# A change to a kernel

A Trainium2 kernel in raw Bass. Each change is traced through the code before it is run; then its result is given, and at the end why.

## The inputs

From the reference program:

~~~python
D_MODEL = 2048
BATCH = 1
SEQ = 512
DEPTH = 1
MIX_WIDTH = D_MODEL
ATTN_WIDTH = MIX_WIDTH // 2
POOL_WIDTH = MIX_WIDTH - ATTN_WIDTH
HEAD_DIM = 64
N_ATTN_HEADS = ATTN_WIDTH // (2 * HEAD_DIM)
ROT_DIM = HEAD_DIM // 4
ROPE_THETA = 500000.0
POOL_WINDOWS = (2, 4, 8, 16)
N_POOL_GROUPS = len(POOL_WINDOWS)
POOL_GROUP = POOL_WIDTH // N_POOL_GROUPS
IN_WIDTH = 4 * ATTN_WIDTH + 2 * POOL_WIDTH
Q_BLOCK = 128
EPS = 1e-6
kernel_name = 'hybrid_diffattn_pool_block'
_drawn_inputs = setup_inputs
def setup_inputs(seed: int = 0) -> dict:
    key = jax.random.key(seed)
    ks = jax.random.split(key, 14)
    nrm = jax.random.normal
    f32 = jnp.float32
    x = nrm(ks[0], (BATCH, SEQ, D_MODEL), f32)
    norm_w = 1.0 + 0.02 * nrm(ks[1], (DEPTH, D_MODEL), f32)
    w_in = nrm(ks[2], (DEPTH, D_MODEL, IN_WIDTH), f32) * D_MODEL ** -0.5
    q_norm_w = 1.0 + 0.02 * nrm(ks[3], (DEPTH, HEAD_DIM), f32)
    k_norm_w = 1.0 + 0.02 * nrm(ks[4], (DEPTH, HEAD_DIM), f32)
    lambda_q1 = 0.1 * nrm(ks[5], (DEPTH, HEAD_DIM), f32)
    lambda_k1 = 0.1 * nrm(ks[6], (DEPTH, HEAD_DIM), f32)
    lambda_q2 = 0.1 * nrm(ks[7], (DEPTH, HEAD_DIM), f32)
    lambda_k2 = 0.1 * nrm(ks[8], (DEPTH, HEAD_DIM), f32)
    subln_w = 1.0 + 0.02 * nrm(ks[9], (DEPTH, 2 * HEAD_DIM), f32)
    w_pool = nrm(ks[10], (DEPTH, N_POOL_GROUPS, POOL_GROUP, POOL_GROUP), f32) * POOL_GROUP ** -0.5
    pool_scale = 1.0 + 0.02 * nrm(ks[11], (DEPTH, POOL_WIDTH), f32)
    w_out = nrm(ks[12], (DEPTH, MIX_WIDTH, D_MODEL), f32) * MIX_WIDTH ** -0.5
    return {'x': x, 'norm_w': norm_w, 'w_in': w_in, 'q_norm_w': q_norm_w, 'k_norm_w': k_norm_w,
            'lambda_q1': lambda_q1, 'lambda_k1': lambda_k1, 'lambda_q2': lambda_q2, 'lambda_k2': lambda_k2,
            'subln_w': subln_w, 'w_pool': w_pool, 'pool_scale': pool_scale, 'w_out': w_out}
def setup_inputs(seed=0):
    import zlib
    import numpy as np
    out = dict(_drawn_inputs(seed))
    spreads = {}
    factors = {'norm_w': 3.41,
     'q_norm_w': 7.305,
     'k_norm_w': 8.0,
     'lambda_q1': 8.0,
     'lambda_q2': 3.2,
     'lambda_k2': 4.922,
     'subln_w': 8.0,
     'pool_scale': 8.0}
    for name, (base, spread) in spreads.items():
        noise = np.random.default_rng([zlib.crc32(name.encode()), seed]).standard_normal(out[name].shape)
        drawn = base * np.exp(spread * noise) if base else spread * noise
        out[name] = __import__('jax').numpy.asarray(drawn.astype(out[name].dtype))
    for name, factor in factors.items():
        out[name] = (out[name] * factor).astype(out[name].dtype)
    return out
~~~

## The kernel

This version passes the check below. Parts that the changes do not touch are left out, as marked.

~~~python
import math
from contextlib import ExitStack
import concourse.bass as bass
from concourse import mybir
F32 = mybir.dt.float32
F32R = mybir.dt.float32r
U8 = mybir.dt.uint8
ALU = mybir.AluOpType
ACT = mybir.ActivationFunctionType
AX_X = mybir.AxisListType.X
P = 128
HEAD_DIM = 64
N_WINDOWS = 4
EPS = 1e-6
LAMBDA_INIT = 0.2
PAD = 8
RAW_SLOTS = 4
W_SLOTS = 4
def hybrid_block(nc, x, x_cols, norm_w, w_in, q_norm_w, k_norm_w, lq1, lk1, lq2, lk2, subln_w, w_pool,
                 pool_scale, w_out, identity, pair_ones, rope_cos, rope_sin, inv_count, out):
    SEQ, D = x.shape
    KT = D // P
    ST = SEQ // P
    A = w_in.shape[1] // 6
    GC = 256
    ROUNDS = A // GC
    UNITS, HALVES = 20, 40
    G_UNITS, G_HALVES = 4, 8
    V_UNITS, V_HALVES = 16, 32
    IN_HALVES = HALVES * (ROUNDS + 1) - G_HALVES
    NC = 512
    KP = KT // 2
    SH = SEQ // 2
    HN = D // 2
    PASSES = 7
    P_HALVES = 2 * KP
    START = 1
    ITEMS = 2 * ST
    SCALE = 1.0 / math.sqrt(HEAD_DIM)
    XW = SEQ + 2 * PAD
    Q, GA, U, GP, K = range(5)
    COLUMNS = (0, 3 * A, 4 * A, 5 * A, A)
    GROUP_BANK = (2, 0, 2, 0, 0)
    V_COLUMN, POOL_BANK = 2 * A, 2
    with ExitStack() as ctx:
        def sb(name, shape, dt=F32):
            return ctx.enter_context(nc.sbuf_tensor(name, shape, dt))
        def sem(name):
            return ctx.enter_context(nc.semaphore(name))
        ARENA = (2 * KT + KT) * SEQ * 4 + RAW_SLOTS * 4096 + 2 * W_SLOTS * 2048 + 3 * 8192 + 2 * 4096 + 2 * 8192 + 21120 + 2 * 2048
# ... lines 51 to 53 left out
        def fixed(name, shape, dt=F32, at=None):
            offset = place[0] if at is None else at
            size = 4
            for n in shape[1:]:
                size *= n
            if at is None:
                place[0] += size
            return nc.alloc_sbuf_tensor_at(name, shape, dt, offset=offset), offset
# ... lines 62 to 94 left out
        gate = sb("gate", [P, 2, SEQ])
# ... lines 96 to 123 left out
        ps = ctx.enter_context(nc.psum_tensor("ps", [P, 8, 512], F32))
        S0, TB, OB = 4, 6, 7
        OUT_BANKS = ((0, 1, 2, 3), (S0, S0 + 1, TB, OB))
        PASS_FRESH = (True, True, True, True, False, True, True)
        PASS_WIDE = (False, True, True, False, True, False, True)
        PASS_LANDED = (0, 16, 16, 16, 32, 16, 48)
        x_turned = mixed[:, :].rearrange("p (k n) -> p k n", k=KT)
        mixed_t = mixed[:, :].rearrange("p (k n) -> p k n", k=KT)
        def block_of(row, col, pair):
            return mixed_t[:, col * KP + 2 * pair:col * KP + 2 * pair + 2, row * SH:(row + 1) * SH]
        def sum_of(pair):
            return form_sum[:, 2 * pair:2 * pair + 2, :]
        def form_fp32(p, pair):
            if p == 0 and pair == KP // 2 - 1:
                return wk(2)[:, :, 0:SH]
            return (block_of(0, 1, pair), block_of(0, 0, pair), sum_of(pair), block_of(0, 1, pair),
                    sum_of(pair), block_of(1, 0, pair), block_of(1, 1, pair))[p]
        def form_pair(split, p, pair):
            at = (p % 2) * (KP // 2) + pair
            return split[:, at, :].rearrange("p (j s) -> p j s", j=2)
        def form_tile(split, p, j, i):
            at = (p % 2) * (KP // 2) + j // 2
            return split[:, at, (j % 2) * SH + i * P:(j % 2) * SH + (i + 1) * P]
        def w_tile(p, j):
            if not PASS_WIDE[p]:
                return tall[:, j, :]
            return raw[:, j, :] if j < RAW_SLOTS else wide_b[:, j - RAW_SLOTS, :]
        def x_part(row, col, b):
            return (x_left, x_right)[col][:, row, b % 2, (b // 2) * NC:(b // 2 + 1) * NC]
        def corner_part(b):
            return corner[:, b % 2, (b // 2) * NC:(b // 2 + 1) * NC]
        eps_diag, ones_f32 = probs[:, 0, :], gate[:, 0, 0:P]
        rstd_line = head_out[0:1, :]
        def wk(i):
            return work[:, i * 2 * XW:(i + 1) * 2 * XW].rearrange("p (c n) -> p c n", c=2)[:, :, PAD:PAD + SEQ]
        def wk_cols(i, a, b):
            return work[:, i * 2 * XW:(i + 1) * 2 * XW].rearrange("p (c n) -> p c n", c=2)[:, :, a:b]
        def twice(t):
            return t[:, :].unsqueeze(1).to_broadcast([P, 2, SEQ])
# ... lines 163 to 170 left out
        sums_raised, gate_ready, pool_gate_ready = sem("sums_raised"), sem("gate_ready"), sem("pool_gate_ready")
# ... lines 172 to 184 left out
        evacuated = sem("evacuated")
# ... lines 186 to 205 left out
        def w_block(row, col, j):
            return w_out_rows[:, row * KP + j, col * HN:(col + 1) * HN]
        def x_block(tensor, row, col):
            return tensor[:, 2 * row:2 * row + 2, col * HN:(col + 1) * HN]
        def w_ring(u):
            part, jp = divmod(u, KP // 2)
            return w_out_rows[:, KP + 2 * jp:KP + 2 * jp + 2, part * NC:(part + 1) * NC]
        def p_halves(p, j, part):
            return IN_HALVES + P_HALVES * p + (part * KP + j if p == 0 else 2 * j + part) + 1
        def form_count(p, pair):
            if p < 2:
                return (7 + p) if pair == KP // 2 - 1 else 3 * p + pair + 1
            return (KP // 2) * p + pair + 1
        def before(m):
            return HALVES - G_HALVES + m
        def v_tile(t, b, part):
            rows = v_all[:, (part * KP + 4 * b) * SEQ:(part * KP + 4 * b + 4) * SEQ].rearrange("p (h n) -> p h n", h=4)
            return rows[:, :, t * P:(t + 1) * P]
        def v_bank(t, b):
            return ps[:, 4 * b + t, :].rearrange("p (h d) -> p h d", h=4)
        def wait_bank(engine, p, b):
            if b % 2 == 0:
                engine.wait_ge(bank_done, 2 * p + b // 2 + 1)
            else:
                engine.wait_ge(w_used, p_halves(p, KP - 1, b // 2))
        block = ctx.enter_context(nc.Block())
        @block.sync
        def _(sp):
            def load_x_cols(n, a, b):
                sp.dma_start(x_turned[:, a:b, :], x_col_tiles[:, a:b, :]).then_inc(x_in[n], 16)
            def load_x_row(t):
                sp.dma_start(x_rows[:, t, :], x_tiles[:, t, :]).then_inc(x_row_in[t], 16)
            def load_v(u):
                b, kp = divmod(u, KP)
                sp.dma_start(raw[:, u % RAW_SLOTS, :].rearrange("p (k n) -> p k n", k=2),
                             w_in_rows[:, 2 * kp:2 * kp + 2, V_COLUMN + b * NC:V_COLUMN + (b + 1) * NC]
                             ).then_inc(raw_in[u % RAW_SLOTS], 16)
            def load_in(g, j, rnd):
                sp.dma_start(raw[:, j, :].rearrange("p (k n) -> p k n", k=4),
                             w_in_rows[:, 4 * j:4 * j + 4, rnd * GC + COLUMNS[g]:rnd * GC + COLUMNS[g] + GC]
                             ).then_inc(raw_in[j], 16)
            def load_ring(u):
                sp.dma_start(raw[:, u % RAW_SLOTS, :].rearrange("p (k n) -> p k n", k=2), w_ring(u)
                             ).then_inc(raw_in[u % RAW_SLOTS], 16)
            def load_wide(j):
                sp.dma_start(w_tile(1, j), w_block(0, 0, j)).then_inc(wide_in[j], 16)
            def load_x(row, col):
                sp.dma_start((x_left, x_right)[col][:, row], x_block(x_tiles, row, col)
                             ).then_inc(x_part_in[2 * row + col], 16)
            def store(row, col):
                sp.dma_start(x_block(out_tiles, row, col), (x_left, x_right)[col][:, row]).then_inc(out_stored, 16)
# ... lines 257 to 272 left out
            for u in range(UNITS):
                sp.wait_ge(w_lo_ready, 2 * u + 2)
                nxt = u + RAW_SLOTS
                if nxt < V_UNITS:
                    load_v(nxt)
                elif nxt < UNITS:
                    load_in(K, nxt - V_UNITS, 0)
                else:
                    load_in(Q, nxt - UNITS, 0)
                if u < 2:
                    load_x_row(2 * u)
                    load_x_row(2 * u + 1)
            def move_k(rnd):
                sp.wait_ge(qk_hi_ready, rnd * 6 + 2)
                sp.dma_start(kh_twice[64:128, 0].bitcast(F32), kh_twice[0:64, 0].bitcast(F32)).then_inc(k_moved, 16)
                sp.dma_start(kh_twice[0:64, 1].bitcast(F32), kh_twice[64:128, 1].bitcast(F32)).then_inc(k_moved, 16)
                sp.wait_ge(k_low_ready, rnd * 2 + 2)
                sp.dma_start(kl_twice[64:128, 0].bitcast(F32), kl_twice[0:64, 0].bitcast(F32)).then_inc(k_moved, 16)
                sp.dma_start(kl_twice[0:64, 1].bitcast(F32), kl_twice[64:128, 1].bitcast(F32)).then_inc(k_moved, 16)
            def move_q(rnd, h):
                sp.wait_ge(q_low_ready, rnd * 4 + 2 * h + 1)
                sp.dma_start(q_stack[64:128, 0, h].bitcast(F32), q_low[0:64, h].bitcast(F32)).then_inc(q_moved[h], 16)
                sp.wait_ge(q_low_ready, rnd * 4 + 2 * h + 2)
                sp.dma_start(q_stack[0:64, 1, h].bitcast(F32), q_low[64:128, h].bitcast(F32)).then_inc(q_moved[h], 16)
            def sp_round(r, last_round=False):
                for unit in range(UNITS - G_UNITS if last_round else UNITS):
                    if unit in (7, 8):
                        move_q(r, unit - 7)
                    sp.wait_ge(w_lo_ready, r * HALVES + before(8) + 2 * unit + 2)
                    g, j = divmod(unit + RAW_SLOTS, G_UNITS)
                    if g < K:
                        load_in(g, j, r)
                    elif last_round:
                        load_ring(j)
                    elif g == K:
                        load_in(K, j, r + 1)
                    else:
                        load_in(Q, j, r + 1)
                    if unit == 6:
                        move_k(r)
            for r in range(ROUNDS - 1):
                sp_round(r)
            sp_round(ROUNDS - 1, last_round=True)
            for u in range(KP):
                sp.wait_ge(w_lo_ready, IN_HALVES + 2 * u + 2)
                if u + RAW_SLOTS < KP:
                    load_ring(u + RAW_SLOTS)
                else:
                    load_wide(u - RAW_SLOTS)
# ... lines 322 to 363 left out
            def add_wide(p, j, row, col):
                pool.wait_ge(w_lo_ready, p_halves(p, j, 1))
                pool.dma_start(w_tile(p, j), w_block(row, col, j), accum_op=ALU.add).then_inc(wide_added[j], 16)
# ... lines 367 to 376 left out
        def _(pe):
# ... lines 378 to 380 left out
            def products(dst, pairs, first, final):
                for i, (lhs, rhs) in enumerate(pairs):
                    last = nc.tensor.matmul(dst, lhs, rhs, start=first and i == 0,
                                            stop=final and i == len(pairs) - 1, skip_group_check=True)
                return last
            def seq_tile(split, k, t):
                return split[:, k, t * P:(t + 1) * P]
# ... lines 388 to 420 left out
            def out_half(h):
# ... lines 422 to 440 left out
                last.then_inc(w_used, 1)
            def pe_round(r, last_round=False):
                for m in range(8, 8 + HALVES):
                    g, hk = divmod(m - 8, G_HALVES)
                    if hk == 0 and g == Q:
                        pe.wait_ge(pool_mixed, r * 2 + START)
                    if hk == 0 and g == GA:
                        pe.wait_ge(qk_normed, r * 3 + 1)
                    if hk == 0 and g == U:
                        pe.wait_ge(qk_normed, r * 3 + 3)
                    if hk == 0 and g == GP:
                        pe.wait_ge(evacuated, r * 3 + 1 + START)
                    if hk == 0 and g == K:
                        pe.wait_ge(evacuated, r * 3 + 3 + START)
                    if last_round and g == K:
                        if hk == 4:
                            pe.wait_ge(pool_mixed, ROUNDS * 2 + START)
                        out_half(2 * hk)
                        out_half(2 * hk + 1)
                    else:
                        in_half(hk, m % W_SLOTS, GROUP_BANK[g], r * HALVES + before(m) + 1)
                    if m in (9, 17):
                        n = int(m == 17)
                        pe.wait_ge(squares_low_ready, r * 4 + n + 1)
                        if n == 0:
                            pe.wait_ge(v_lo_ready, 2 * ST)
                            pe.wait_ge(rstd_ready, r * 4 + START)
                        else:
                            pe.wait_ge(qk_normed, r * 3 + 1)
# ... lines 470 to 474 left out
                    if 0 <= i < ITEMS and not odd:
# ... lines 476 to 478 left out
                        if i == 0:
                            pe.wait_ge(k_moved, r * 64 + 64)
                            pe.wait_ge(rstd_ready, r * 4 + 2 + START)
                        else:
                            pe.wait_ge(exp_done, r * (2 * ITEMS) + 2 * i)
# ... lines 484 to 499 left out
                    if m in (35, 43):
                        h = int(m == 43)
                        pe.wait_ge(at_lo_ready, r * ITEMS + ST * (h + 1))
                        pe.wait_ge(head_normed, r * 2 + h + START)
                        for t in range(ST):
                            hi = v_all[:, (2 * r + h) * SEQ + t * P:(2 * r + h) * SEQ + (t + 1) * P]
# ... lines 506 to 516 left out
                    if m == 39:
                        pe.wait_ge(evacuated, r * 3 + 2 + START)
                        pe.wait_ge(diff_lo_ready, r + 1 + START)
                        pe.wait_ge(wp_lo_ready, r + 1 + START)
                        for c in range(2):
                            for k in range(2):
# ... lines 523 to 539 left out
            pe_round(ROUNDS - 1, last_round=True)
            pe.wait_ge(rstd_ready, ROUNDS * 4 + START)
            pe.wait_ge(exp_done, ROUNDS * (2 * ITEMS))
            pe.wait_ge(head_normed, ROUNDS * 2 + START)
            for h in range(P_HALVES, PASSES * P_HALVES):
                out_half(h)
        @block.scalar
        def _(act):
# ... lines 548 to 552 left out
            def x_high(q):
                act.wait_ge(x_in[q if q < 2 else 1 + q // 2], 16)
                for kk in range(2):
                    k = 2 * q + kk
                    nc.scalar.activation(h_hi[:, k, :], x_turned[:, k, :], ACT.Copy,
                                         scale=nw[:, k:k + 1]).then_inc(h_hi_ready, 1)
            def x_stats(t):
                if t:
                    act.wait_ge(x_squared, t)
                act.wait_ge(x_row_in[t], 16)
                nc.scalar.activation(at_hi[:, :, :].rearrange("p t n -> p (t n)"), x_rows[:, t, :], ACT.Square,
                                     accum_out=x_ss[:, t:t + 1]).then_inc(x_squared, 1)
                if t == ST - 1:
                    act.wait_ge(x_squared, ST)
                    nc.scalar.activation(x_rms[:, :], x_ss[:, :], ACT.Ln, bias=eps_t[:, :],
                                         scale=1.0 / D).then_inc(x_logged, 1)
                    act.wait_ge(x_logged, 1)
                    nc.scalar.activation(x_rms[:, :], x_rms[:, :], ACT.Exp, scale=-0.5).then_inc(x_rms_ready, 1)
            def split_first(n):
                unit, part = divmod(n, 2)
                if part == 0:
                    act.wait_ge(raw_in[unit % RAW_SLOTS], (unit // RAW_SLOTS + 1) * 16)
                if n >= W_SLOTS:
                    act.wait_ge(w_used, n - W_SLOTS + 1)
                nc.scalar.copy(w_hi[:, n % W_SLOTS, :], raw[:, unit % RAW_SLOTS, part * 512:part * 512 + 512]
                               ).then_inc(w_hi_ready, 1)
            def split_high(m, r):
                unit, part = divmod(m, 2)
                if part == 0:
                    act.wait_ge(raw_in[unit % RAW_SLOTS],
                                r * (UNITS // RAW_SLOTS * 16) + (V_UNITS + unit) // RAW_SLOTS * 16 + 16)
                act.wait_ge(w_used, r * HALVES + before(m) - W_SLOTS + 1)
                nc.scalar.copy(w_hi[:, m % W_SLOTS, :], raw[:, unit % RAW_SLOTS, part * 512:part * 512 + 512]
                               ).then_inc(w_hi_ready, 1)
            def v_high(t, b):
                act.wait_ge(x_rstd_ready, 1)
                act.wait_ge(w_used, (b + 1) * KT)
                nc.scalar.activation(v_tile(t, b, 0), v_bank(t, b), ACT.Copy, scale=x_rstd[:, t:t + 1]
                                     ).then_inc(v_hi_ready, 1)
            def log_exp(dst, src, width, bias, count):
                nc.scalar.activation(dst, src, ACT.Ln, bias=bias, scale=1.0 / width).then_inc(log_ready, 1)
                act.wait_ge(log_ready, count)
                nc.scalar.activation(dst, dst, ACT.Exp, scale=-0.5).then_inc(rstd_ready, 1)
            def rstd(dst, src, width, count):
                act.wait_ge(squares_summed, count)
                log_exp(dst, src, width, eps_t[:, :], count)
            def squares(full, high, src):
                nc.scalar.activation(full, src, ACT.Square).then_inc(squares_ready, 1)
                nc.scalar.activation(high, src, ACT.Square).then_inc(squares_ready, 1)
            def form_high(p, pair):
                if p == 0:
                    act.wait_ge(w_used, IN_HALVES - G_HALVES + 2)
                    act.wait_ge(pool_mixed, 2 * pair + 2 + START)
                elif p == 1:
                    act.wait_ge(w_used, IN_HALVES - G_HALVES + 4)
                    act.wait_ge(head_mixed, 2 * pair + 2 + START)
                else:
                    act.wait_ge(w_used, p_halves(p - 2, KP - 1, 1))
                if p == 2:
                    act.wait_ge(form_summed, pair + 1)
                elif p == 3 or p == 4:
                    act.wait_ge(form_summed, KP // 2 + 2 * pair + 2)
                elif p == 5:
                    act.wait_ge(form_summed, 3 * (KP // 2) + pair + 1)
                nc.scalar.copy(form_pair(h_hi, p, pair), form_fp32(p, pair)).then_inc(form_hi_ready, 1)
# ... lines 618 to 632 left out
            def act_round(r, last_round=False):
                for m in range(8, 8 + HALVES):
                    if m in (8, 16):
                        n = m // 8 - 1
                        act.wait_ge(w_used, r * HALVES + before(m))
                        if n == 0:
                            act.wait_ge(pool_mixed, r * 2 + START)
                        squares(wk(3 * n), sq_hi, ps[:, 2 * n:2 * n + 2, :])
                    if m in (10, 18):
# ... lines 642 to 644 left out
                        if n == 0:
                            act.wait_ge(rstd_ready, r * 4 + 1 + START)
                            nc.scalar.activation(wk(1), wk(0), ACT.Square).then_inc(rstd_squared, 1)
                    if m == 17:
                        act.wait_ge(qk_rotated, r * 3 + 1)
                        for c in range(2):
                            rows = slice(64 * c, 64 * c + 64)
                            nc.scalar.copy(kh_twice[rows, c], wk(0)[rows]).then_inc(qk_hi_ready, 1)
                    if m in (19, 21):
                        h = (m - 19) // 2
                        act.wait_ge(qk_rotated, r * 3 + 1 + h + 1)
                        for c in range(2):
                            rows = slice(64 * c, 64 * c + 64)
                            nc.scalar.copy(q_stack[rows, c, h], wk(0)[rows, h]).then_inc(qk_hi_ready, 1)
                    if not last_round or m + 3 < 8 + HALVES - G_HALVES:
                        split_high(m + 3, r)
                    else:
                        split_form_w(m - 37 if m < 41 else 2 * m - 78)
                    if m == 10:
                        act.wait_ge(pool_mixed, r * 2 + START)
                        act.dma_start(wp_raw[:, :].rearrange("p (k n) -> p k n", k=2),
                                      w_pool[:, bass.ds(r * 2, 2), :]).then_inc(wp_in, 16)
                        act.dma_start(inv_cnt[:, :], inv_count[bass.ds(r, 1), :].to_broadcast([P, SEQ])
                                      ).then_inc(inv_in, 16)
# ... lines 669 to 683 left out
                                                     bias=neg_max[:, c:c + 1], scale=SCALE,
                                                     accum_out=row_sum[:, c:c + 1]).then_inc(exp_done, 1)
                    if m == 38:
                        act.wait_ge(diff_ready, r + 1)
                        for h in range(2):
                            act.wait_ge(q_moved[h], r * 32 + 32)
                        nc.scalar.copy(diff_hi, wk(4)).then_inc(diff_hi_ready, 1)
                        act.wait_ge(wp_in, r * 16 + 16)
                        nc.scalar.copy(wp_hi, wp_raw[:, :]).then_inc(wp_hi_ready, 1)
                    if last_round and 35 <= m < 38:
                        form_high(0, m - 35)
                    if m == 40:
                        nc.scalar.preload_act_table(ACT.Silu)
                        act.wait_ge(evacuated, r * 3 + 1 + START)
                        nc.scalar.activation(gate[:, :, :], gate[:, :, :], ACT.Silu).then_inc(gate_ready, 1)
                        act.wait_ge(evacuated, r * 3 + 3 + START)
                        nc.scalar.activation(wk(0), wk(0), ACT.Silu).then_inc(pool_gate_ready, 1)
                        nc.scalar.preload_act_table_set(LN_EXP)
                    if m in (39, 44):
                        h = int(m == 44)
                        act.wait_ge(head_done, r * 2 + h + 1)
                        act.wait_ge(head_mixed, r * 2 + h + START)
                        act.wait_ge(scored, r * ITEMS + ITEMS)
                        squares(head_out[:, :], hsq_hi, ps[:, OB, :])
                    if last_round and 38 <= m < 41:
                        form_high(1, m - 38)
                    if m == 42:
                        rstd(head_out[:, :], ps[:, S0, :], 2 * HEAD_DIM, r * 4 + 3)
                    if last_round and m == 42:
                        form_high(0, KP // 2 - 1)
                    if m == 46:
                        rstd(head_out[:, :], ps[:, TB, :], 2 * HEAD_DIM, r * 4 + 4)
                    if last_round and m == 46:
                        act.wait_ge(head_done, ROUNDS * 2)
                        nc.scalar.copy(mixed[:, (KT - 2) * SEQ:].rearrange("p (c n) -> p c n", c=2), wk(2)
                                       ).then_inc(pool_placed, 1)
                    if last_round and m >= 41:
                        split_form_w(2 * m - 77)
            act.wait_ge(nw_in, 16)
            for q in range(2):
                x_high(q)
                split_first(2 * q)
                split_first(2 * q + 1)
            for n in range(1, HALVES):
                if n % 2 and n <= 11:
                    x_high((n + 3) // 2)
                if n == 8:
                    act.wait_ge(lam_summed, 1)
                    nc.scalar.activation(lam_exp[:, :], lam_sum[:, :], ACT.Exp).then_inc(lam_exped, 1)
                split_first(n + 3)
                if 9 <= n <= 12:
                    x_stats(n - 9)
                if KT < n <= KT + ST:
                    v_high(n - KT - 1, 0)
                if 2 * KT < n <= 2 * KT + ST:
                    v_high(n - 2 * KT - 1, 1)
            with act.Fori(0, ROUNDS - 1) as r:
                act_round(r)
            act_round(ROUNDS - 1, last_round=True)
            form_high(1, KP // 2 - 1)
            for h in range(18, PASSES * P_HALVES):
# ... lines 745 to 753 left out
        def _(dve):
            steps = [0]
            def setup(ins):
                steps[0] += 1
                ins.then_inc(setup_step, 1)
                dve.wait_ge(setup_step, steps[0])
# ... lines 760 to 762 left out
            def x_low(q):
                for kk in range(2):
                    k = 2 * q + kk
                    dve.wait_ge(h_hi_ready, k + 1)
                    nc.vector.scalar_tensor_tensor(
                        out=h_lo[:, k, :], in0=x_turned[:, k, :], scalar=nw[:, k:k + 1],
                        in1=h_hi[:, k, :].bitcast(F32), op0=ALU.mult, op1=ALU.subtract).then_inc(h_lo_ready, 1)
            def split_rest(slot, src, count):
                dve.wait_ge(w_hi_ready, count)
                nc.vector.tensor_tensor(w_lo[:, slot, :], src, w_hi[:, slot, :].bitcast(F32), ALU.subtract
                                        ).then_inc(w_lo_ready, 1)
            def raw_half(n):
                return raw[:, (n // 2) % RAW_SLOTS, (n % 2) * 512:(n % 2) * 512 + 512]
            def split_low(m, r):
                split_rest(m % W_SLOTS, raw_half(m), r * HALVES + before(m) + 1)
            def split_form_low(h):
                p, hj = divmod(h, P_HALVES)
                src = raw_half(h) if p == 0 else w_tile(p, hj // 2)[:, (hj % 2) * 512:(hj % 2) * 512 + 512]
                split_rest(h % W_SLOTS, src, IN_HALVES + h + 1)
            def v_low(t, b):
                dve.wait_ge(v_hi_ready, b * ST + t + 1)
                nc.vector.scalar_tensor_tensor(out=v_tile(t, b, 1), in0=v_bank(t, b), scalar=x_rstd[:, t:t + 1],
                                               in1=v_tile(t, b, 0).bitcast(F32), op0=ALU.mult, op1=ALU.subtract
                                               ).then_inc(v_lo_ready, 1)
            def scale_evac(to, g):
                bank = GROUP_BANK[g]
                return nc.vector.tensor_tensor(to, ps[:, bank:bank + 2, :], twice(rstd_row), ALU.mult)
            def form_low(p, pair):
                dve.wait_ge(form_hi_ready, form_count(p, pair))
                nc.vector.tensor_tensor(form_pair(h_lo, p, pair), form_fp32(p, pair),
                                        form_pair(h_hi, p, pair).bitcast(F32), ALU.subtract
                                        ).then_inc(form_lo_ready, 1)
            def dve_round(r, last_round=False):
                step = [0]
                def chain(ins):
                    step[0] += 1
                    ins.then_inc(dve_step, 1)
                    dve.wait_ge(dve_step, r * STEPS + step[0])
                def k_low(c):
                    rows = slice(64 * c, 64 * c + 64)
                    dve.wait_ge(qk_hi_ready, r * 6 + c + 1)
                    nc.vector.tensor_tensor(kl_twice[rows, c], wk(0)[rows], kh_twice[rows, c].bitcast(F32),
                                            ALU.subtract).then_inc(k_low_ready, 1)
                def q_low_part(h, c):
                    rows = slice(64 * c, 64 * c + 64)
                    dve.wait_ge(qk_hi_ready, r * 6 + 2 + 2 * h + c + 1)
                    nc.vector.tensor_tensor(q_low[rows, h], wk(0)[rows, h], q_stack[rows, c, h].bitcast(F32),
                                            ALU.subtract).then_inc(q_low_ready, 1)
                def q_turn(h):
                    nc.vector.scalar_tensor_tensor(out=wk(0)[:, h], in0=ps[:, 2 + h, :], scalar=qw[:, :],
                                                   in1=wk(3)[:, h], op0=ALU.mult, op1=ALU.mult
                                                   ).then_inc(qk_normed, 1)
                    dve.wait_ge(qk_normed, r * 3 + 1 + h + 1)
                    nc.vector.tensor_tensor(wk(2)[:, h], wk(0)[:, h], cos_t[:, :], ALU.mult)
                    chain(nc.vector.stream_shuffle(wk(1)[:, h], wk(0)[:, h], ROPE_PARTNER))
                    chain(nc.vector.tensor_tensor(wk(1)[:, h], wk(1)[:, h], sin_t[:, :], ALU.mult))
                    nc.vector.tensor_tensor(wk(0)[:, h], wk(2)[:, h], wk(1)[:, h], ALU.add).then_inc(qk_rotated, 1)
                def mix_pool(to):
                    dve.wait_ge(pool_done, r + 1)
                    dve.wait_ge(scale_in, r * 16 + 16)
                    dve.wait_ge(pool_gate_ready, r + 1)
                    for c in range(2):
                        nc.vector.scalar_tensor_tensor(
                            out=to(c), in0=ps[:, POOL_BANK + c, :], scalar=p_scale[:, c:c + 1], in1=wk(0)[:, c, :],
                            op0=ALU.mult, op1=ALU.mult).then_inc(pool_mixed, 1)
                for m in range(8, 8 + HALVES):
# ... lines 829 to 837 left out
                    if m == 24:
                        dve.wait_ge(w_used, r * HALVES + before(24))
                        scale_evac(gate[:, :, :], GA).then_inc(evacuated, 1)
                    if m == 32:
                        dve.wait_ge(w_used, r * HALVES + before(32))
                        scale_evac(wk(0), U).then_inc(evacuated, 1)
                    if m == 40:
                        dve.wait_ge(w_used, r * HALVES + before(40))
                        scale_evac(wk(0), GP).then_inc(evacuated, 1)
                    if m in (9, 17):
                        n = (m - 9) // 8
# ... lines 849 to 868 left out
                    if m == 18:
                        k_low(1)
                        dve.wait_ge(k_low_ready, r * 2 + 2)
                        dve.wait_ge(rstd_ready, r * 4 + 2 + START)
                        q_turn(0)
                    if m == 20:
# ... lines 875 to 879 left out
                    if 1 <= i <= ITEMS and not odd:
                        dve.wait_ge(exp_done, r * (2 * ITEMS) + 2 * i)
                        chain(nc.vector.reciprocal(row_inv[:, :], row_sum[:, :]))
                        nc.vector.tensor_tensor(coef[:, :], row_inv[:, 1:2], neg_lam[:, :], ALU.mult)
                        chain(nc.vector.tensor_scalar(probs[:, 0, :], probs[:, 0, :], row_inv[:, 0:1], None,
                                                      ALU.mult))
                        nc.vector.scalar_tensor_tensor(out=probs[:, 0, :], in0=probs[:, 1, :],
                                                       scalar=coef[:, :], in1=probs[:, 0, :],
                                                       op0=ALU.mult, op1=ALU.add).then_inc(attn_ready, 1)
                    if not last_round or m + 3 < 8 + HALVES - G_HALVES:
                        split_low(m + 3, r)
                    else:
                        split_form_low(m - 37 if m < 41 else 2 * m - 78)
                    if last_round and 35 <= m < 38:
                        form_low(0, m - 35)
                    if m in (40, 45):
                        h = int(m == 45)
                        dve.wait_ge(squares_ready, r * 8 + 2 * h + 6)
                        nc.vector.tensor_tensor(hsq_lo, head_out[:, :], hsq_hi.bitcast(F32), ALU.subtract
                                                ).then_inc(squares_low_ready, 1)
                    if 0 <= i < ITEMS and not odd:
                        dve.wait_ge(scored, r * ITEMS + i + 1)
                        chain(nc.vector.reduce_max(row_max[:, :], ps[:, S0:S0 + 2, :], AX_X))
                        nc.vector.tensor_scalar(neg_max[:, :], row_max[:, :], -SCALE, None, ALU.mult
# ... lines 904 to 911 left out
                    if m == 33:
                        dve.wait_ge(evacuated, r * 3 + 2 + START)
                        chain(nc.vector.tensor_tensor(wk_cols(1, 1, 527), wk_cols(0, 0, 526), wk_cols(0, 1, 527),
                                                      ALU.add))
# ... lines 916 to 926 left out
                        chain(nc.vector.tensor_tensor(wk(4), chosen, twice(inv_cnt), ALU.mult))
                        nc.vector.tensor_tensor(wk(4), wk(4), wk(0), ALU.subtract).then_inc(diff_ready, 1)
                    if m == 38:
                        dve.wait_ge(diff_hi_ready, r + 1)
                        nc.vector.tensor_tensor(diff_lo, wk(4), diff_hi.bitcast(F32), ALU.subtract
                                                ).then_inc(diff_lo_ready, 1)
                        dve.wait_ge(wp_hi_ready, r + 1)
                        nc.vector.tensor_tensor(wp_lo, wp_raw[:, :], wp_hi.bitcast(F32),
                                                ALU.subtract).then_inc(wp_lo_ready, 1)
                    if last_round and 38 <= m < 41:
                        form_low(1, m - 38)
                    if last_round and m == 42:
                        mix_pool(lambda c: wk(2)[:, c, :])
                        form_low(0, KP // 2 - 1)
                    if not last_round and m == 45:
                        dve.wait_ge(head_done, r * 2 + 2)
                        mix_pool(lambda c: mixed[:, bass.ds(r * (2 * SEQ) + (KP + c) * SEQ, SEQ)])
                    if m in (43, 47):
                        h = int(m == 47)
                        dve.wait_ge(rstd_ready, r * 4 + 3 + h + START)
                        dve.wait_ge(gate_ready, r + 1)
                        nc.vector.scalar_tensor_tensor(out=head_out[:, :], in0=ps[:, OB, :], scalar=sw[:, :],
                                                       in1=head_out[:, :], op0=ALU.mult, op1=ALU.mult
                                                       ).then_inc(head_normed, 1)
                        dve.wait_ge(head_normed, r * 2 + h + 1 + START)
                        nc.vector.tensor_tensor(mixed[:, bass.ds(r * (2 * SEQ) + h * SEQ, SEQ)], head_out[:, :],
                                                gate[:, h, :], ALU.mult).then_inc(head_mixed, 1)
                    if last_round and m >= 41:
                        split_form_low(2 * m - 77)
# ... lines 956 to 961 left out
            for n in range(1, HALVES):
# ... lines 963 to 969 left out
                    nc.vector.reduce_sum(lam_sum[:, :], lam_prod[:, :, :], AX_X).then_inc(lam_summed, 1)
                    dve.wait_ge(const_in, CONSTS * 16)
                    setup(nc.vector.tensor_scalar(sw[:, :], sw[:, :], 1.0 - LAMBDA_INIT, None, ALU.mult))
                    setup(nc.vector.tensor_copy(ones_pair_r[:, :], ones_pair[:, :]))
                    setup(nc.vector.memset(ones_all_r[:, :].bitcast(F32), 1.0))
                if n == 10:
                    dve.wait_ge(lam_exped, 1)
                    setup(nc.vector.tensor_tensor(neg_lam[:, :], lam_exp[:, 1:2], lam_exp[:, 0:1], ALU.subtract))
                    setup(nc.vector.tensor_scalar(neg_lam[:, :], neg_lam[:, :], LAMBDA_INIT, None, ALU.subtract))
                if n == 14:
                    dve.wait_ge(x_squared, ST)
                    dve.wait_ge(ident_in, 16)
                    setup(nc.vector.tensor_scalar(x_eps[:, :], x_ss[:, :], HEAD_DIM * EPS / D,
                                                  HEAD_DIM * EPS * EPS, ALU.mult, ALU.add))
                    for t in range(ST):
                        nc.vector.tensor_scalar(eps_diag[:, t * P:(t + 1) * P], ident[:, :], x_eps[:, t:t + 1],
                                                None, ALU.mult).then_inc(eps_diag_ready, 1)
                    dve.wait_ge(eps_diag_ready, ST)
                    dve.wait_ge(x_rms_ready, 1)
# ... lines 989 to 1008 left out
            def form_sum_of(to, left, right):
                nc.vector.tensor_tensor(to, left, right, ALU.subtract).then_inc(form_summed, 1)
            def read_bank(p, b):
                wait_bank(dve, p, b)
                bank = ps[:, OUT_BANKS[p % 2][b], :]
                if p == 0:
                    dve.wait_ge(x_part_in[0], 16)
                    to = x_part(0, 0, b)
                    ins = nc.vector.tensor_tensor(to, bank, to, ALU.add)
                elif p == 1:
                    dve.wait_ge(bank_read, b + 1)
                    to = x_part(0, 0, b)
                    ins = nc.vector.tensor_tensor(to, bank, to, ALU.add)
                elif p == 2:
                    dve.wait_ge(x_part_in[2], 16)
                    to = x_part(1, 0, b)
                    ins = nc.vector.tensor_tensor(to, bank, to, ALU.add)
                elif p == 3:
                    dve.wait_ge(x_part_in[1], 16)
                    to = x_part(0, 1, b)
                    ins = nc.vector.tensor_tensor(to, bank, to, ALU.add)
                elif p == 4:
                    dve.wait_ge(first_copied, b + 1)
                    ins = nc.vector.tensor_tensor(corner_part(b), bank, corner_part(b), ALU.subtract)
                elif p == 5:
                    dve.wait_ge(x_summed, 4 + b + 1)
                    to = x_part(1, 1, b)
                    nc.vector.tensor_tensor(to, to, bank, ALU.subtract).then_inc(x_summed, 1)
                    to = x_part(1, 0, b)
                    ins = nc.vector.tensor_tensor(to, bank, to, ALU.add)
                else:
                    dve.wait_ge(x_summed, 12 + b + 1)
                    to = x_part(1, 0, b)
                    ins = nc.vector.tensor_tensor(to, bank, to, ALU.add)
                ins.then_inc(bank_read, 1)
            def add_corner(row, col, b, op):
                to = x_part(row, col, b)
                nc.vector.tensor_tensor(to, to, corner_part(b), op).then_inc(x_summed, 1)
            form_low(1, KP // 2 - 1)
            for h in range(18, PASSES * P_HALVES):
# ... lines 1049 to 1052 left out
                if p == 1 and hj in (2, 5, 8, 11):
                    pair = (hj - 2) // 3
                    if pair == 0:
                        dve.wait_ge(head_mixed, ROUNDS * 2 + START)
                        dve.wait_ge(pool_placed, 1)
                    form_sum_of(sum_of(pair), block_of(1, 0, pair), block_of(1, 1, pair))
# ... lines 1059 to 1082 left out
                if p == 6 and hj in (2, 3, 4, 5):
                    read_bank(5, hj - 2)
                if p == 6 and hj in (7, 8, 9, 10):
                    dve.wait_ge(bank_read, 20 + hj - 7 + 1)
                    add_corner(1, 0, hj - 7, ALU.subtract)
            for b in range(4):
                read_bank(PASSES - 1, b)
CONSTS = 8
LN_EXP = "natural_log_exp_and_others"
WARM = 22
STEPS = 38
ROPE_PARTNER = list(range(8, 16)) + list(range(0, 8)) + list(range(16, 32))
def kernel(x, norm_w, w_in, q_norm_w, k_norm_w, lambda_q1, lambda_k1, lambda_q2, lambda_k2, subln_w,
           w_pool, pool_scale, w_out):
    import numpy as np
    import concourse.bacc as bacc
    from concourse.bass_utils import run_bass_kernel_spmd
    f = np.float32
    seq, d = x.shape[1], x.shape[2]
    identity = np.eye(P, dtype=f)
    pair_ones = np.kron(np.eye(2, dtype=f), np.ones((HEAD_DIM, HEAD_DIM), f))
    half = HEAD_DIM // 8
    inv_freq = (500000.0 ** (-np.arange(0, 2 * half, 2, dtype=np.float64) / (2 * half))).astype(f)
    ang = np.arange(seq, dtype=f)[None, :] * inv_freq[:, None]
    cos, sin = np.cos(ang.astype(np.float64)).astype(f), np.sin(ang.astype(np.float64)).astype(f)
    rope_cos, rope_sin = np.ones((P, seq), f), np.zeros((P, seq), f)
    for c in (0, HEAD_DIM):
        rope_cos[c:c + half], rope_cos[c + half:c + 2 * half] = cos, cos
        rope_sin[c:c + half], rope_sin[c + half:c + 2 * half] = -sin, sin
    pos = np.arange(seq)
    inv_count = np.stack([1.0 / (np.minimum(pos + w - 1 - w // 2, seq - 1) - np.maximum(pos - w // 2, 0) + 1)
                          for w in (2, 4, 8, 16)]).astype(f)
    tiled = w_pool[0].shape[1] // P
    arrays = {
        "x": x[0], "x_cols": np.transpose(x[0]), "norm_w": np.transpose(np.reshape(norm_w, (-1, P))), "w_in": w_in[0], "q_norm_w": np.reshape(q_norm_w, (-1, 1)),
        "k_norm_w": np.reshape(k_norm_w, (-1, 1)), "lq1": lambda_q1, "lk1": lambda_k1, "lq2": lambda_q2,
        "lk2": lambda_k2, "subln_w": np.reshape(subln_w, (-1, 1)),
        "w_pool": np.reshape(np.transpose(np.reshape(w_pool[0], (-1, P, w_pool.shape[3])), (1, 0, 2)),
                             (P, N_WINDOWS * tiled, w_pool.shape[3])),
        "pool_scale": np.transpose(np.reshape(pool_scale, (-1, P))), "w_out": w_out[0],
        "identity": identity, "pair_ones": pair_ones, "rope_cos": rope_cos, "rope_sin": rope_sin,
        "inv_count": inv_count,
    }
    arrays = {n: np.ascontiguousarray(a) for n, a in arrays.items()}
    nc = bacc.Bacc("TRN2", target_bir_lowering=False, num_devices=1, dynamic_dma_scratch_size=2048)
    args = [nc.dram_tensor(f"in_{n}", a.shape, mybir.dt.from_np(a.dtype), kind="ExternalInput").ap()
            for n, a in arrays.items()]
    out = nc.dram_tensor("out", (seq, d), F32, kind="ExternalOutput").ap()
    hybrid_block(nc, *args, out)
    r = run_bass_kernel_spmd(nc, [{f"in_{n}": a for n, a in arrays.items()}], core_ids=[0])
    return r.results[0]["out"].reshape(1, seq, d)
~~~

## The check

Each version is built for the chip and then run in the instruction-level simulator with its race detector on. The run must end, and the outputs must be finite and agree with the reference within bounds. A version can fail by a data race, a semaphore race, a deadlock, NaN or inf, wrong values, a read of memory that it has not written, or a refusal by the build. The simulator fills memory that was never written with NaN and refuses most reads of bytes that still belong to an earlier tile.

## Change 1, to the kernel above

~~~diff
--- before.py
+++ after.py
@@ -213,8 +213,6 @@
         def p_halves(p, j, part):
             return IN_HALVES + P_HALVES * p + (part * KP + j if p == 0 else 2 * j + part) + 1
         def form_count(p, pair):
-            if p < 2:
-                return (7 + p) if pair == KP // 2 - 1 else 3 * p + pair + 1
             return (KP // 2) * p + pair + 1
         def before(m):
             return HALVES - G_HALVES + m
@@ -279,9 +277,8 @@
                     load_in(K, nxt - V_UNITS, 0)
                 else:
                     load_in(Q, nxt - UNITS, 0)
-                if u < 2:
-                    load_x_row(2 * u)
-                    load_x_row(2 * u + 1)
+                if 1 <= u <= ST:
+                    load_x_row(u - 1)
             def move_k(rnd):
                 sp.wait_ge(qk_hi_ready, rnd * 6 + 2)
                 sp.dma_start(kh_twice[64:128, 0].bitcast(F32), kh_twice[0:64, 0].bitcast(F32)).then_inc(k_moved, 16)
@@ -296,6 +293,8 @@
                 sp.dma_start(q_stack[0:64, 1, h].bitcast(F32), q_low[64:128, h].bitcast(F32)).then_inc(q_moved[h], 16)
             def sp_round(r, last_round=False):
                 for unit in range(UNITS - G_UNITS if last_round else UNITS):
+                    if unit == 6:
+                        move_k(r)
                     if unit in (7, 8):
                         move_q(r, unit - 7)
                     sp.wait_ge(w_lo_ready, r * HALVES + before(8) + 2 * unit + 2)
@@ -308,8 +307,6 @@
                         load_in(K, j, r + 1)
                     else:
                         load_in(Q, j, r + 1)
-                    if unit == 6:
-                        move_k(r)
             for r in range(ROUNDS - 1):
                 sp_round(r)
             sp_round(ROUNDS - 1, last_round=True)
@@ -656,6 +653,8 @@
                         for c in range(2):
                             rows = slice(64 * c, 64 * c + 64)
                             nc.scalar.copy(q_stack[rows, c, h], wk(0)[rows, h]).then_inc(qk_hi_ready, 1)
+                    if last_round and m == 41:
+                        form_high(0, KP // 2 - 1)
                     if not last_round or m + 3 < 8 + HALVES - G_HALVES:
                         split_high(m + 3, r)
                     else:
@@ -690,14 +689,13 @@
                         nc.scalar.copy(diff_hi, wk(4)).then_inc(diff_hi_ready, 1)
                         act.wait_ge(wp_in, r * 16 + 16)
                         nc.scalar.copy(wp_hi, wp_raw[:, :]).then_inc(wp_hi_ready, 1)
-                    if last_round and 35 <= m < 38:
-                        form_high(0, m - 35)
+                    if last_round and 34 <= m < 37:
+                        form_high(0, m - 34)
                     if m == 40:
                         nc.scalar.preload_act_table(ACT.Silu)
-                        act.wait_ge(evacuated, r * 3 + 1 + START)
-                        nc.scalar.activation(gate[:, :, :], gate[:, :, :], ACT.Silu).then_inc(gate_ready, 1)
                         act.wait_ge(evacuated, r * 3 + 3 + START)
                         nc.scalar.activation(wk(0), wk(0), ACT.Silu).then_inc(pool_gate_ready, 1)
+                        nc.scalar.activation(gate[:, :, :], gate[:, :, :], ACT.Silu).then_inc(gate_ready, 1)
                         nc.scalar.preload_act_table_set(LN_EXP)
                     if m in (39, 44):
                         h = int(m == 44)
@@ -705,12 +703,10 @@
                         act.wait_ge(head_mixed, r * 2 + h + START)
                         act.wait_ge(scored, r * ITEMS + ITEMS)
                         squares(head_out[:, :], hsq_hi, ps[:, OB, :])
-                    if last_round and 38 <= m < 41:
-                        form_high(1, m - 38)
+                    if last_round and 43 <= m < 46:
+                        form_high(1, m - 43)
                     if m == 42:
                         rstd(head_out[:, :], ps[:, S0, :], 2 * HEAD_DIM, r * 4 + 3)
-                    if last_round and m == 42:
-                        form_high(0, KP // 2 - 1)
                     if m == 46:
                         rstd(head_out[:, :], ps[:, TB, :], 2 * HEAD_DIM, r * 4 + 4)
                     if last_round and m == 46:
@@ -731,8 +727,8 @@
                     act.wait_ge(lam_summed, 1)
                     nc.scalar.activation(lam_exp[:, :], lam_sum[:, :], ACT.Exp).then_inc(lam_exped, 1)
                 split_first(n + 3)
-                if 9 <= n <= 12:
-                    x_stats(n - 9)
+                if 11 <= n <= 14:
+                    x_stats(n - 11)
                 if KT < n <= KT + ST:
                     v_high(n - KT - 1, 0)
                 if 2 * KT < n <= 2 * KT + ST:
@@ -886,12 +882,12 @@
                         nc.vector.scalar_tensor_tensor(out=probs[:, 0, :], in0=probs[:, 1, :],
                                                        scalar=coef[:, :], in1=probs[:, 0, :],
                                                        op0=ALU.mult, op1=ALU.add).then_inc(attn_ready, 1)
+                    if last_round and m == 41:
+                        mix_pool(lambda c: wk(2)[:, c, :])
                     if not last_round or m + 3 < 8 + HALVES - G_HALVES:
                         split_low(m + 3, r)
                     else:
                         split_form_low(m - 37 if m < 41 else 2 * m - 78)
-                    if last_round and 35 <= m < 38:
-                        form_low(0, m - 35)
                     if m in (40, 45):
                         h = int(m == 45)
                         dve.wait_ge(squares_ready, r * 8 + 2 * h + 6)
@@ -933,11 +929,12 @@
                         dve.wait_ge(wp_hi_ready, r + 1)
                         nc.vector.tensor_tensor(wp_lo, wp_raw[:, :], wp_hi.bitcast(F32),
                                                 ALU.subtract).then_inc(wp_lo_ready, 1)
-                    if last_round and 38 <= m < 41:
-                        form_low(1, m - 38)
-                    if last_round and m == 42:
-                        mix_pool(lambda c: wk(2)[:, c, :])
+                    if last_round and 35 <= m < 38:
+                        form_low(0, m - 35)
+                    if last_round and m == 41:
                         form_low(0, KP // 2 - 1)
+                    if last_round and 44 <= m < 47:
+                        form_low(1, m - 44)
                     if not last_round and m == 45:
                         dve.wait_ge(head_done, r * 2 + 2)
                         mix_pool(lambda c: mixed[:, bass.ds(r * (2 * SEQ) + (KP + c) * SEQ, SEQ)])
@@ -976,7 +973,7 @@
                     dve.wait_ge(lam_exped, 1)
                     setup(nc.vector.tensor_tensor(neg_lam[:, :], lam_exp[:, 1:2], lam_exp[:, 0:1], ALU.subtract))
                     setup(nc.vector.tensor_scalar(neg_lam[:, :], neg_lam[:, :], LAMBDA_INIT, None, ALU.subtract))
-                if n == 14:
+                if n == 15:
                     dve.wait_ge(x_squared, ST)
                     dve.wait_ge(ident_in, 16)
                     setup(nc.vector.tensor_scalar(x_eps[:, :], x_ss[:, :], HEAD_DIM * EPS / D,
@@ -1089,7 +1086,7 @@
                 read_bank(PASSES - 1, b)
 CONSTS = 8
 LN_EXP = "natural_log_exp_and_others"
-WARM = 22
+WARM = 16
 STEPS = 38
 ROPE_PARTNER = list(range(8, 16)) + list(range(0, 8)) + list(range(16, 32))
 def kernel(x, norm_w, w_in, q_norm_w, k_norm_w, lambda_q1, lambda_k1, lambda_q2, lambda_k2, subln_w,
~~~

### Trace

1. The hunks in order.
   - `form_count`: special case for p < 2 dropped.
   - SP start: `load_x_row(u - 1)` for u = 1..4; semaphores `x_row_in`.
   - `sp_round`: `move_k` goes before the wait and load of unit 6; `k_moved`, `kh_twice`, `kl_twice`.
   - ACT: `form_high(0, 3)` from m=42 to m=41, before the weight split; `form_high(0, 0..2)` from m=35..37 to 34..36.
   - ACT m=40: gate Silu goes after the pool gate Silu and one `evacuated` wait goes.
   - ACT: `form_high(1, 0..2)` from m=38..40 to 43..45; `x_stats` from n=9..12 to 11..14.
   - DVE: last `mix_pool` from m=42 to 41; `form_low(0, 0..2)` later inside m=35..37; `form_low(0, 3)` at m=41; `form_low(1, 0..2)` at m=44..46; eps step from n=14 to 15.
   - `WARM` 22 to 16.

2. Constants: A=1024, ROUNDS=4, KT=16, KP=8, ST=4, ITEMS=8, IN_HALVES=40*5-8=192, P_HALVES=16. Last round r=3: after PE half m, `w_used` is 120+32+m+1 = 153+m, so m=39 gives 192.

3. `form_count`. New ACT order is (0,0),(0,1),(0,2) at m=34..36, (0,3) at 41, (1,0),(1,1),(1,2) at 43..45, (1,3) after the round. Increments of `form_hi_ready` are 1..8, and `(KP // 2) * p + pair + 1` gives 1..4 and 5..8. DVE order is 35, 36, 37, 41, 44, 45, 46, after, the same sequence. Pass 2 starts at 9 under both formulas. The PE waits on the forms lie in `out_half`, left out.

4. Does the earlier `form_high(0, 0)` overwrite h_hi that PE still reads? It waits `w_used >= IN_HALVES - G_HALVES + 2` = 186, which is PE half m=33. Its targets are h_hi[0], [1], [2]. The body of `in_half` is left out; eight halves over sixteen k tiles give two tiles each, so m=32 and 33 cover tiles 0..3. The guard is in the function and moved with it. Source pair 2 is mixed tiles 12, 13, under `pool_mixed >= 7` (START 1 plus three rounds of 2), met before round 3. No overwrite.

5. Can ACT at m=34 stall PE? PE m=33 needs w_hi split at ACT m=30 and w_lo from DVE m=30; GP needs `evacuated` of DVE m=24. None lies behind ACT m=34.

6. `form_low(0, ..)` at m=35..37 now follows the window sums. It waits counts 1..3, signalled by ACT m=34..36. `out_half(0)` at PE m=40 comes later. `diff_ready` on DVE stands earlier in the text, so ACT m=38 is not held by a cycle.

7. Last `mix_pool`, DVE m=41. It waits `pool_done >= 4`, `scale_in >= 64`, `pool_gate_ready >= 4`. PE's pool products are at m=39, after `evacuated` 3r+2+START, `diff_lo_ready` and `wp_lo_ready` from DVE m=38. The pool gate comes from ACT m=40 behind `evacuated` 3r+3+START, raised at DVE m=40. ACT reaches it after squares at m<=39, which need `head_done` 7 from PE m=35. All producers are ahead of m=41. The issue place of the `scale_in` transfer is left out.

8. Is there a ring among ACT m=41, DVE m=41 and PE? ACT `form_high(0, 3)` waits `pool_mixed >= 2*3+2+1` = 9, from DVE `mix_pool`, which precedes `split_form_low(4)`. ACT then does `split_form_w(4)`, DVE subtracts half 4, then `form_low(0, 3)` waits count 4, already signalled. Half 4 reuses the slot of half 0, read by `out_half(0)` at PE m=40, which needs only the first form. No ring.

9. Continuing: splits at m=42 are 6, 7 (slots freed by out 2, 3, PE m=41); at 43 are 8, 9 (out 4, 5, PE m=42); at 44 are 10, 11 (out 6, 7, PE m=43, needing pair 3 from DVE m=41). At 47 they are 16, 17, freed by out 12, 13 of PE m=46. PE m=44 waits `pool_mixed` 9 before banks 2 and 3 are reused. This now arrives sooner.

10. Pass 1 forms. ACT m=44 squares wait `head_done` 8 from PE m=43, which waits `head_normed` of DVE m=43, which waits rstd from ACT m=42. DVE m=44 `form_low(1, 0)` waits count 5 from ACT m=43; m=45 waits 6 from ACT m=44; m=46 waits 7 from ACT m=45. The latest, DVE m=46, precedes the rstd consumer at m=47, and ACT m=45 needs nothing of DVE m=46. In the last round PE starts pass 1 at half 16, after m=47. No hang from the delay.

11. wk(2) in the last round. DVE writes it at m=41; readers are ACT `form_high(0, 3)` (after `pool_mixed` 9), DVE `form_low(0, 3)` (ordered through ACT's `form_hi_ready`), and the ACT m=46 copy. Earlier wk(2) uses include the rotary and window work, on DVE before `diff_ready`. The earlier write meets no pending reader in the printed lines.

12. Gate Silu lost `act.wait_ge(evacuated, r * 3 + 1 + START)`. Is gate written by then? The preceding wait is for 3r+3+START; the DVE queue is strict FIFO and gate's increment at m=24 is two counts earlier. With only DVE raising it in the round, the greater count includes it. The gate's consumer waits `gate_ready` at DVE m=43; `mix_pool` reads only wk(0), under `pool_gate_ready`. The swapped order leaves each signal on its own data.

13. `move_k` before unit 6's wait for w_lo. Its removed guard was count 40r+54, i.e. half m=21, split at DVE m=18. It still waits `qk_hi_ready` 6r+2 (ACT m=17) and `k_low_ready` 2r+2 (DVE m=18, before that split). Could the DMA hit kh_twice while PE reads it for round r-1? ACT m=8 and m=16 waited on `w_used` of this round; the Trainium skill says matmuls complete in program order, so old scores were finished. The kl copies follow DVE's `k_low`, itself behind ACT. Halves needed for ACT m=17 and DVE m=18 were loaded by units before 6, and the delayed load serves m=28, so SP cannot starve them.

14. `x_stats`. Row 3 is issued at u=4 after w_lo 10, long before ACT n=14. Squares chain through `x_squared`, so scratch at_hi is ordered. DVE n=15 waits `x_squared` 4 and `x_rms_ready` from ACT n=14; ACT n=14's split of 17 waits `w_used` 14, which earlier DVE work feeds. `v_high` starts at n=17 and waits `x_rstd_ready`, which orders it after the row reads. The address of x_rows and the PE's place for the eps sums are left out; later loads only come later than former users of that space.

15. `WARM` has no printed use. A smaller positive constant changes no count printed.

16. Weighing: every moved form keeps its guards, and its counter sequence matches the new formula. The riskiest new access is the write and read of wk(2) at m=41, closed by `act.wait_ge(pool_mixed, 2 * pair + 2 + START)` with value 9 and by `mix_pool` standing ahead of the split. Residual doubt sits in left-out lines around x_rows and the startup order. The forecast is a pass.

Verdict before the run: it passes the check (chance of passing: 83 in 100).

### Result

The version passed the check. It also gave the right result on a Trainium2 chip.

## Why change 1 passed

A near version deadlocked:

~~~text
DeadlockException: Deadlock detected!
simulate(): machine quiescent with 24 timeline(s) still parked — deadlock:
  core 0 I-356: parked on SemWait { wait: SyncWait { sync_type: semaphore, id: 142, ant_name: Some("w_lo_ready"), wait_mode: sem_ge_imm, wait_value: Some(198), wait_reg: None }, receive_overhead_ns: 0 }
  core 0 I-3884: parked on SemWait { wait: SyncWait { sync_type: semaphore, id: 142, ant_name: Some("w_lo_ready"), wait_mode: sem_ge_imm, wait_value: Some(198), wait_reg: None }, receive_overhead_ns: 29 }
[cut]
~~~

From that version to this one:

~~~diff
--- before.py
+++ after.py
@@ -214,6 +214,4 @@
             return IN_HALVES + P_HALVES * p + (part * KP + j if p == 0 else 2 * j + part) + 1
         def form_count(p, pair):
-            if p < 2:
-                return (7 + p) if pair == KP // 2 - 1 else 3 * p + pair + 1
             return (KP // 2) * p + pair + 1
         def before(m):
~~~

The easiest place to break was the pairing of `form_hi_ready` with its consumer. ACT now issues `form_high(0, KP // 2 - 1)` at m=41 and the first three pass 1 forms at m=43..45, so the last pass 0 form is the fourth increment. `return (KP // 2) * p + pair + 1` asks for 4 there, and for 5..7 in the next three.

The near version kept `(7 + p) if pair == KP // 2 - 1`, so DVE at m=41 waited for 7. It had just run `split_form_low(4)`, which brings `w_lo_ready` to 192 + 5 = 197. `split_form_low(5)`, the 198th increment, stands behind that wait.

PE's out half 5 at m=42 needs it, and so does SP's `sp.wait_ge(w_lo_ready, IN_HALVES + 2 * u + 2)` at u=2. These are likely the two parked instructions, since the message names no engine. ACT raises the seventh form only at m=45, and at m=44 it waits for `head_done` 8 from PE m=43, so the ring closes. Likely it stops sooner, in the split of half 9.

The rule comes from the code: the threshold that a consumer relies on must reach at least its producer's place in the increment order, and the increment it awaits must not depend on work behind the wait. The message confirms the missing 198.

The trace in hindsight. The forecast was right. Step 3 decided it: it paired the ACT order with counts 1..8 and found DVE consuming in the same sequence. Steps 8 to 10 checked the ring through splits and PE, though they did not work out what the old count would do.

Step 12 is false in "`mix_pool` reads only wk(0)": it also reads `ps[:, POOL_BANK + c, :]` and `p_scale[:, c:c + 1]`. Its point that `mix_pool` does not read `gate` holds.

Step 4 inferred the tile order of `in_half`. Steps 3, 8 and 9 leaned on unseen `out_half` or `split_form_w`. Step 7 left the `scale_in` transfer open, step 14 the placement of `x_rows`, and step 15 the use of `WARM`. The passing run settles these doubts for the checker, and the chip gave the right result.

To carry over. When calls that raise a shared counting semaphore are reordered, renumber each consumer's threshold from the new producer order, then check that no producer needed for it depends on work queued behind that wait.
